# A change to a kernel

A Trainium2 kernel in Tile for eight cores. Each change is traced through the code before it is run; then its result is given, and at the end why.

## The inputs

From the reference program:

~~~python
D_MODEL = 1024
BATCH = 1
SEQ = 4096
DEPTH = 1
MIX_WIDTH = D_MODEL
CONV_WIDTH = MIX_WIDTH // 2
ATTN_HEADS = 8
HEAD_DIM = (MIX_WIDTH - CONV_WIDTH) // ATTN_HEADS
ATTN_WIDTH = ATTN_HEADS * HEAD_DIM
CONV_K = 3
DILATED_CONFIGS = ((128, 1), (512, 4), (2048, 16))
Q_BLOCK = 128
NUM_BUCKETS = 32
MAX_DISTANCE = 1024
EPS = 1e-6
NEG = -1e30
kernel_name = "hybrid_shortconv_dilated_attn_block"
_drawn_inputs = setup_float32
def setup_float32(seed: int = 0) -> dict:
    key = jax.random.key(0)
    ks = jax.random.split(key, 9)
    proj_cols = 4 * CONV_WIDTH + 4 * ATTN_WIDTH
    x = jax.random.normal(ks[0], (BATCH, SEQ, D_MODEL), jnp.float32)
    norm_w = 1.0 + 0.05 * jax.random.normal(ks[1], (D_MODEL,), jnp.float32)
    w_in = jax.random.normal(ks[2], (D_MODEL, proj_cols), jnp.float32) * D_MODEL ** -0.5
    conv_w = jax.random.normal(ks[3], (CONV_K, CONV_WIDTH), jnp.float32) * CONV_K ** -0.5
    conv_b = 0.01 * jax.random.normal(ks[4], (CONV_WIDTH,), jnp.float32)
    q_norm_w = 1.0 + 0.05 * jax.random.normal(ks[5], (HEAD_DIM,), jnp.float32)
    k_norm_w = 1.0 + 0.05 * jax.random.normal(ks[6], (HEAD_DIM,), jnp.float32)
    rel_bias = 0.5 * jax.random.normal(ks[7], (NUM_BUCKETS, ATTN_HEADS), jnp.float32)
    w_out = jax.random.normal(ks[8], (MIX_WIDTH, D_MODEL), jnp.float32) * MIX_WIDTH ** -0.5
    return {"x": x, "norm_w": norm_w, "w_in": w_in, "conv_w": conv_w, "conv_b": conv_b,
            "q_norm_w": q_norm_w, "k_norm_w": k_norm_w, "rel_bias": rel_bias, "w_out": w_out}
def setup_float32(seed=0):
    import zlib
    import numpy as np
    out = dict(_drawn_inputs(seed))
    spreads = {}
    factors = {'conv_b': 8.0, 'q_norm_w': 8.0, 'k_norm_w': 8.0, 'rel_bias': 3.227}
    for name, (base, spread) in spreads.items():
        noise = np.random.default_rng([zlib.crc32(name.encode()), seed]).standard_normal(out[name].shape)
        drawn = base * np.exp(spread * noise) if base else spread * noise
        out[name] = __import__('jax').numpy.asarray(drawn.astype(out[name].dtype))
    for name, factor in factors.items():
        out[name] = (out[name] * factor).astype(out[name].dtype)
    return out
def setup_inputs():
    return {k: jnp.asarray(v).astype(jnp.bfloat16) for k, v in setup_float32(0).items()}
~~~

## The kernel

This version passes the check below.

~~~python
import contextlib
import math
import numpy as np
import concourse.bass as bass
from concourse import mybir
F32 = mybir.dt.float32
F16 = mybir.dt.float16
BF16 = mybir.dt.bfloat16
ACT = mybir.ActivationFunctionType
ALU = mybir.AluOpType
ALL = [list(range(8))]
NEG = -1e30
EPS = 1e-6
DIL = (1, 4, 16)
def input_shard_spec():
    return {}
def _bucket(rel):
    n = np.abs(rel)
    nf = np.maximum(n, 1).astype(np.float32)
    large = 8 + (np.log(nf / np.float32(8)) / np.float32(math.log(128.0)) * np.float32(8)).astype(np.int32)
    large = np.minimum(large, 15)
    return np.where(rel > 0, 16, 0) + np.where(n < 8, n, large)
def _consts():
    onehot = np.zeros((33, 3, 512), np.float32)
    for g, d in enumerate(DIL):
        for i in range(512):
            rel = i - 255
            if abs(rel) <= 64:
                onehot[int(_bucket(np.array(rel * d))), g, i] = 1.0
            else:
                onehot[32, g, i] = NEG
    p = np.arange(128)
    sel = np.zeros((128, 40, 128), np.float32)
    s = 0
    for d in (4, 16):
        w = 128 // d
        for r in range(d):
            sel[:, s, :] = (p[None, :] % d == r) & (p[None, :] // d == p[:, None] % w)
            s += 1
    for d in (4, 16):
        w = 128 // d
        for t in range(d):
            sel[:, s, :] = (p[None, :] // w == t) & (p[None, :] % w == p[:, None] // d)
            s += 1
    msk = np.zeros((128, 40), np.float32)
    msk[:, 0:4] = p[:, None] // 32 == np.arange(4)[None]
    msk[:, 4:20] = p[:, None] // 8 == np.arange(16)[None]
    msk[:, 20:24] = p[:, None] % 4 == np.arange(4)[None]
    msk[:, 24:40] = p[:, None] % 16 == np.arange(16)[None]
    blk = np.kron(np.eye(2), np.ones((64, 64))) / 64.0
    return onehot, sel, msk, blk
def kernel(tc, ins, outs):
    nc = tc.nc
    import ml_dtypes
    from concourse.libnrt import PhysicalAddress, get_dma_mask_from_physical, logical_to_physical_core_id
    bf = ml_dtypes.bfloat16
    xf = ins["x"].rearrange("b s d -> (b s) d")
    outf = outs[0].rearrange("b s d -> (b s) d")
    onehot_np, sel_np, msk_np, blk_np = _consts()
    hm_np = np.ones((8, 8, 1), np.float32)
    hm_np[0, 0] = 0.0
    hm_np[7, 7] = 0.0
    blob_np = np.concatenate([np.eye(128), blk_np, msk_np], axis=1)
    c_blob = nc.inline_tensor(blob_np.astype(bf), name="c_blob")
    c_onehot = nc.inline_tensor(onehot_np.astype(bf).reshape(33, 1536), name="c_onehot")
    c_sel = nc.inline_tensor(sel_np.astype(bf).reshape(128, 40 * 128), name="c_sel")
    c_hm = nc.inline_tensor(hm_np, name="c_hm")
    bline = nc.dram_tensor("bline", [3, 128 * 512 + 512], BF16)
    vdram = nc.dram_tensor("vdram", [4096, 64], F16)
    KB = 1024
    ET = mybir.EngineType
    pid = nc.partition_id()
    first = pid == 0
    nc.scalar.preload_act_table_set("natural_log_exp_and_others")
    with (
        tc.sbuf_pool(name="const", bufs=1) as cp,
        tc.sbuf_pool(name="ovl", bufs=1) as op,
        tc.sbuf_pool(name="work", bufs=2) as wp,
        tc.psum_pool(name="ps", bufs=4) as pp,
        contextlib.ExitStack() as stack,
    ):
        stack.enter_context(tc.manual_schedule(engines={ET.PE, ET.Activation, ET.DVE, ET.Pool, ET.SP}))
        xs = cp.tile([128, 4, 1024], BF16, name="xs")
        def load_x(j):
            nc.sync.dma_start(out=xs[:, j, :], in_=xf[bass.ds(pid * 128 + 1024 * j, 128), :])
        load_x(0)
        load_x(1)
        zero = cp.tile([128, 512], BF16, name="zero")
        nc.vector.memset(zero[:], 0.0)
        epsb = cp.tile([128, 1], F32, name="epsb")
        nc.vector.memset(epsb[:], EPS)
        nw8 = cp.tile([8, 128], BF16, name="nw8")
        nc.scalar.dma_start(out=nw8[:], in_=ins["norm_w"].rearrange("(k p) -> k p", p=128))
        blob = cp.tile([128, 296], BF16, name="blob")
        nc.scalar.dma_start(out=blob[:], in_=c_blob[:, :])
        blk, msk = blob[:, 128:256], blob[:, 256:296]
        rb = cp.tile([33, 1], BF16, name="rb")
        nc.vector.memset(rb[:], 1.0)
        nc.gpsimd.dma_start(out=rb[0:32, :], in_=ins["rel_bias"][:, bass.ds(pid, 1)], allow_slow_non_contiguous=True)
        small = cp.tile([128, 2], BF16, name="small")
        nc.gpsimd.dma_start(out=small[0:64, 0:1], in_=ins["q_norm_w"].rearrange("(c o) -> c o", o=1))
        nc.gpsimd.dma_start(out=small[64:128, 0:1], in_=ins["k_norm_w"].rearrange("(c o) -> c o", o=1))
        onehot = op.tile([33, 3, 512], BF16, name="onehot", offset=104 * KB)
        nc.gpsimd.dma_start(out=onehot[:], in_=c_onehot.rearrange("k (g w) -> k g w", g=3))
        ident = cp.tile([128, 128], F16, name="ident")
        nc.vector.tensor_copy(out=ident[:], in_=blob[:, 0:128])
        wsrc = ins["w_in"].rearrange("(k p) c -> p k c", p=128)
        wsec = {}
        def load_sec(name, sec, off):
            wsec[name] = op.tile([128, 8, 512], BF16, name="w" + name, offset=off)
            nc.sync.dma_start(out=wsec[name][:], in_=wsrc[:, :, 512 * sec : 512 * sec + 512])
        wqk = op.tile([128, 8, 2, 512], BF16, name="wqk", offset=0)
        def load_qk(hh, k0, k1):
            for s in range(2):
                c0 = 2048 + 512 * s + 256 * hh
                nc.sync.dma_start(out=wqk[:, k0:k1, s, 256 * hh : 256 * hh + 256], in_=wsrc[:, k0:k1, c0 : c0 + 256])
        load_qk(0, 0, 4)
        load_x(2)
        load_qk(0, 4, 8)
        load_x(3)
        load_qk(1, 0, 8)
        xh = cp.tile([8, 1024], BF16, name="xh")
        nc.sync.dma_start(out=xh[0:1, :], in_=xf[bass.ds((pid * 128 + 4095) & 4095, 1), :])
        nc.sync.dma_start(out=xh[1:4, :], in_=xf[1023 : 1023 + 3072, :].rearrange("(j r) d -> j r d", j=3)[:, bass.ds(pid * 128, 1), :])
        nc.sync.dma_start(out=xh[4:7, :], in_=xf[128 : 128 + 3072, :].rearrange("(j r) d -> j r d", j=3)[:, bass.ds(pid * 128, 1), :])
        nc.sync.dma_start(out=xh[7:8, :], in_=xf[bass.ds((pid * 128 + 3200) & 4095, 1), :])
        hm = cp.tile([8, 1], F32, name="hm")
        nc.sync.dma_start(out=hm[:], in_=c_hm[bass.ds(pid, 1), :, :].rearrange("o r c -> (o r) c"))
        cwr = cp.tile([16, 128], BF16, name="cwr")
        nc.sync.dma_start(out=cwr[0:12, :], in_=ins["conv_w"].rearrange("t (b c) -> (t b) c", c=128))
        nc.sync.dma_start(out=cwr[12:16, :], in_=ins["conv_b"].rearrange("(b c) -> b c", c=128))
        load_sec("v", 6, 16 * KB)
        load_sec("u", 0, 48 * KB)
        load_sec("gc", 2, 56 * KB)
        load_sec("za", 7, 24 * KB)
        load_sec("zc", 3, 32 * KB)
        load_sec("gb", 1, 40 * KB)
        sel = cp.tile([128, 40, 128], BF16, name="sel")
        woc = cp.tile([128, 4, 1024], BF16, name="woc")
        warm = pp.tile([128, 512], F32, name="O", bufs=2)
        def dummies(n):
            for i in range(n):
                nc.tensor.matmul(warm[:], zero[:, 0:128], zero[:], start=True, stop=True, skip_group_check=True)
        dummies(14)
        nwT = cp.tile([128, 8], F32, name="nwT")
        pw = pp.tile([128, 8], BF16, name="mm", bufs=2)
        nc.tensor.transpose(pw[:], nw8[:], blob[0:8, 0:8])
        hT = op.tile([128, 8, 4, 128], F16, name="hT", offset=96 * KB)
        hTh = cp.tile([128, 8, 8], F16, name="hTh")
        vs = op.tile([128, 8, 4, 64], F16, name="vs", offset=72 * KB)
        def norm_scale(src, n):
            ss = wp.tile([128, 1], F32, name="ss", bufs=4)
            junk = wp.tile([128, 1024], BF16, name="junk", tag="X2", bufs=1)
            nc.scalar.activation(out=junk[0:n, :], in_=src, func=ACT.Square, accum_out=ss[0:n, :])
            lg = wp.tile([128, 1], F32, name="lg", bufs=4)
            nc.scalar.activation(out=lg[0:n, :], in_=ss[0:n, :], func=ACT.Ln, scale=1.0 / 1024, bias=epsb[0:n, :])
            rs = wp.tile([128, 1], F32, name="rs", bufs=4)
            nc.scalar.activation(out=rs[0:n, :], in_=lg[0:n, :], func=ACT.Exp, scale=-0.5)
            return rs
        def norm_mul(src, rs, n, act=False):
            hn = wp.tile([128, 1024], F16, name="hn", tag="hn", bufs=2)
            if act:
                nc.scalar.mul(hn[0:n, :], src, rs[0:n, :])
            else:
                nc.vector.tensor_scalar(out=hn[0:n, :], in0=src, scalar1=rs[0:n, :], scalar2=None, op0=ALU.mult)
            return hn
        def v_proj(j):
            ps = pp.tile([128, 512], F32, name="s")
            for k in range(8):
                nc.tensor.matmul(ps[:], hT[:, k, j, :], wsec["v"][:, k, :], start=(k == 0), stop=(k == 7))
            return ps
        def v_out(j, ps):
            nc.scalar.copy(out=vs[:, :, j, :], in_=ps[:].rearrange("p (h e) -> p h e", h=8))
        qkp = {}
        def qk_part(h, j0, nj, k0=0, k1=8):
            if h not in qkp:
                qkp[h] = pp.tile([128, 512], F32, name="mm", bufs=2) if h % 2 else pp.tile([128, 512], F32, name="s")
            for k in range(k0, k1):
                for s in range(2):
                    nc.tensor.matmul(qkp[h][64 * s : 64 * s + 64, 128 * j0 : 128 * j0 + 128 * nj], wqk[:, k, s, 64 * h : 64 * h + 64],
                                     hT[:, k, j0 : j0 + nj, :], start=(k == 0), stop=(k == 7))
        def transposed(j):
            pt = pp.tile([128, 8, 128], F16, name="s")
            for k in range(8):
                nc.tensor.transpose(pt[:, k, :], hns[j][:, 128 * k : 128 * k + 128], ident[:])
            return pt
        rss, hns = {}, {}
        def hT_out(j, pt):
            nc.vector.tensor_tensor(out=hT[:, :, j, :], in0=pt[:], in1=nwT[:].unsqueeze(2).to_broadcast((128, 8, 128)), op=ALU.mult)
        def stats(j, act=False):
            rss[j] = norm_scale(xs[:, j, :], 128)
            hns[j] = norm_mul(xs[:, j, :], rss[j], 128, act=act)
        stats(0)
        nc.vector.tensor_copy(out=nwT[:], in_=pw[:])
        hT_out(0, transposed(0))
        stats(1, act=True)
        dummies(3)
        for h in range(2):
            qk_part(h, 0, 1, 0, 4)
        hT_out(1, transposed(1))
        for h in range(2, 4):
            qk_part(h, 0, 1, 0, 4)
        stats(2)
        for h in range(4):
            qk_part(h, 0, 1, 4, 8)
        pt = transposed(2)
        stats(3)
        hT_out(2, pt)
        for h in range(2):
            qk_part(h, 1, 1)
        pt = transposed(3)
        for h in range(2, 4):
            qk_part(h, 1, 1)
        hT_out(3, pt)
        for h in range(4):
            qk_part(h, 2, 1)
        nrm = cp.tile([128, 1], F32, name="nrm")
        nc.vector.tensor_copy(out=nrm[:], in_=small[:, 0:1])
        nc.vector.tensor_scalar(out=nrm[0:64, :], in0=nrm[0:64, :], scalar1=0.125, scalar2=None, op0=ALU.mult)
        qks = op.tile([128, 4, 8, 128], F16, name="qks", offset=64 * KB)
        lhsb = cp.tile([33, 128], BF16, name="lhsb")
        bl = op.tile([128, 3, 512], BF16, name="bl", offset=107 * KB)
        tab = cp.tile([128, 3, 384], BF16, name="tab")
        cw = cp.tile([128, 16], F32, name="cw")
        def qk_proj(h):
            if h < 4:
                qk_part(h, 3, 1)
            else:
                qk_part(h, 0, 4)
            ps = qkp[h]
            sq = wp.tile([128, 512], BF16, name="sq", bufs=3)
            nc.scalar.activation(out=sq[:], in_=ps[:], func=ACT.Square)
            return ps, sq
        def qk_norm(h, ps, sq):
            pn = pp.tile([128, 512], F32, name="O", bufs=2)
            nc.tensor.matmul(pn[:], blk, sq[:], start=True, stop=True)
            lg = wp.tile([128, 512], F32, name="f5", tag="f5", bufs=5)
            nc.scalar.activation(out=lg[:], in_=pn[:], func=ACT.Ln, bias=epsb[:])
            rs = wp.tile([128, 512], F32, name="f5", tag="f5", bufs=5)
            nc.scalar.activation(out=rs[:], in_=lg[:], func=ACT.Exp, scale=-0.5)
            nc.vector.scalar_tensor_tensor(out=qks[:, :, h, :], in0=ps[:].rearrange("p (j t) -> p j t", j=4), scalar=nrm[:],
                                           in1=rs[:].rearrange("p (j t) -> p j t", j=4),
                                           op0=ALU.mult, op1=ALU.mult)
        def bias_line(g):
            if g == 0:
                nc.vector.tensor_copy(out=lhsb[:], in_=rb[:].to_broadcast((33, 128)))
            pb = pp.tile([128, 512], F32, name="s")
            nc.tensor.matmul(pb[:], lhsb[:], onehot[:, g, :], start=True, stop=True)
            nc.vector.tensor_copy(out=bl[:, g, :], in_=pb[:])
        pend = []
        for h in range(8):
            pend.append((h, *qk_proj(h)))
            if h in (2, 4, 6, 7):
                for _ in range(2 if h < 7 else 1):
                    qk_norm(*pend.pop(0))
            if h < 3:
                bias_line(h)
            elif h == 3:
                nc.sync.dma_start(out=bline[:, 0 : 128 * 512].rearrange("g (q w) -> q g w", w=512), in_=bl[:])
                rsh = norm_scale(xh[:], 8)
                nc.vector.tensor_tensor(out=rsh[0:8, :], in0=rsh[0:8, :], in1=hm[:], op=ALU.mult)
                hnh = norm_mul(xh[:], rsh, 8)
            elif h == 5:
                pt = pp.tile([128, 8, 8], F16, name="s")
                for k in range(8):
                    nc.tensor.transpose(pt[:, k, :], hnh[0:8, 128 * k : 128 * k + 128], ident[0:8, 0:8])
                nc.vector.tensor_tensor(out=hTh[:], in0=pt[:], in1=nwT[:].unsqueeze(2).to_broadcast((128, 8, 8)), op=ALU.mult)
            elif h == 6:
                nc.sync.dma_start(out=tab[:], in_=bline[:, 127 : 127 + 128 * 511].rearrange("g (q w) -> q g w", w=511)[:, :, 0:384])
                pw = pp.tile([128, 16], F32, name="s")
                nc.tensor.matmul(pw[:], cwr[:], ident[0:16, 0:16], start=True, stop=True)
                nc.vector.tensor_scalar(out=cw[:], in0=pw[:], scalar1=0.5, scalar2=None, op0=ALU.mult)
        NT = {0: 32, 1: 8, 2: 2}
        def tiles_of(half):
            return {
                0: [(0, 0, 16 * half + t) for t in range(16)],
                1: [(1, r, 4 * half + t) for r in range(4) for t in range(4)],
                2: [(2, r, half) for r in range(16)],
            }
        def start_of(g, pi):
            return min(max(2 * pi - 1, 0), 2 * NT[g] - 4)
        asil = cp.tile([128, 8, 2, 128], BF16, name="asil")
        pc = cp.tile([128, 4, 4, 130], BF16, name="pc")
        yc = cp.tile([128, 4, 512], BF16, name="yc")
        v4s = "p (j t) -> p j t"
        us = {}
        tcv = cp.tile([128, 4, 512], BF16, name="tcv")
        def posts(name, cb, ps):
            if name in ("za", "zc"):
                th = wp.tile([128, 512], F32, name="f5", tag="f5", bufs=5)
                out = asil[:, 2 * cb : 2 * cb + 2, :, :].rearrange("p h f t -> p (h f t)") if name == "za" else yc[:, cb, :]
                return [(1, lambda: nc.scalar.activation(out=th[:], in_=ps[:], func=ACT.Tanh, scale=0.5)),
                        (11, lambda: nc.vector.scalar_tensor_tensor(out=out, in0=th[:], scalar=1.0, in1=ps[:], op0=ALU.add, op1=ALU.mult))]
            if name == "gb":
                return [(2, lambda: nc.vector.tensor_tensor(out=yc[:, cb, :], in0=ps[:], in1=yc[:, cb, :], op=ALU.mult))]
            if name == "u":
                us[cb] = wp.tile([128, 512], F32, name="f5", tag="f5", bufs=5)
                if cb % 2:
                    return [(2, lambda: nc.scalar.copy(out=us[cb][:], in_=ps[:]))]
                return [(2, lambda: nc.vector.tensor_copy(out=us[cb][:], in_=ps[:]))]
            if name == "gc":
                return [(2, lambda: nc.vector.tensor_tensor(out=pc[:, cb, :, 1:129], in0=ps[:].rearrange(v4s, j=4),
                                                            in1=us[cb][:].rearrange(v4s, j=4), op=ALU.mult))]
        def conv(cb):
            t = wp.tile([128, 4, 128], F32, name="cv", tag="hn", bufs=2)
            nc.gpsimd.tensor_scalar(out=t[:], in0=pc[:, cb, :, 1:129], scalar1=cw[:, 4 + cb : 5 + cb], scalar2=cw[:, 12 + cb : 13 + cb],
                                    op0=ALU.mult, op1=ALU.add)
            for off, tap in ((0, 0), (2, 8)):
                t2 = wp.tile([128, 4, 128], F32, name="cv2", tag="hn", bufs=2)
                nc.gpsimd.tensor_scalar(out=t2[:], in0=pc[:, cb, :, off : off + 128], scalar1=cw[:, tap + cb : tap + cb + 1], scalar2=1.0,
                                        op0=ALU.mult, op1=ALU.mult)
                out = t[:] if off == 0 else tcv[:, cb, :].rearrange(v4s, j=4)
                nc.gpsimd.tensor_tensor(out=out, in0=t[:], in1=t2[:], op=ALU.add)
        def conv_gate(cb):
            nc.vector.tensor_tensor(out=yc[:, cb, :], in0=yc[:, cb, :], in1=tcv[:, cb, :], op=ALU.mult)
        cnt = [0]
        def projections(items):
            late = []
            def tick():
                for e in late:
                    e[0] -= 1
                for e in [e for e in late if e[0] <= 0]:
                    late.remove(e)
                    e[1]()
            for name, cb in items:
                if name == "halo":
                    ph = pp.tile([128, 2, 4, 2, 4], F32, name="O", bufs=2)
                    for s, nm_ in enumerate(("u", "gc")):
                        for c in range(4):
                            for k in range(8):
                                nc.tensor.matmul(ph[:, s, c, :, :], wsec[nm_][:, k, 128 * c : 128 * c + 128], hTh[:, k, :],
                                                 start=(k == 0), stop=(k == 7))
                            tick()
                            yield
                    uh = wp.tile([128, 4, 2, 4], F32, name="uh", bufs=1)
                    late.append([3, lambda: nc.vector.tensor_copy(out=uh[:], in_=ph[:, 0])])
                    late.append([4, lambda: nc.vector.tensor_tensor(out=pc[:, :, :, 0:130:129].rearrange("p b j s -> p b s j"), in0=ph[:, 1],
                                                                    in1=uh[:], op=ALU.mult)])
                    continue
                cnt[0] += 1
                ps = pp.tile([128, 512], F32, name=("mm", "mm", "O")[cnt[0] % 3], bufs=2)
                if name == "za":
                    for hh in range(2):
                        for k in range(8):
                            for jj in range(2):
                                c0 = 64 * (2 * cb + hh)
                                nc.tensor.matmul(ps[64 * jj : 64 * jj + 64, 256 * hh : 256 * hh + 256], wsec["za"][:, k, c0 : c0 + 64],
                                                 hT[:, k, jj::2, :], start=(k == 0), stop=(k == 7))
                            if k % 2:
                                tick()
                                if (hh, k) != (1, 7):
                                    yield
                    late += [list(e) for e in posts(name, cb, ps)]
                    yield
                    continue
                for k in range(8):
                    nc.tensor.matmul(ps[:], wsec[name][:, k, 128 * cb : 128 * cb + 128], hT[:, k, :, :], start=(k == 0), stop=(k == 7))
                    tick()
                    if k < 7:
                        yield
                late += [list(e) for e in posts(name, cb, ps)]
                yield
            while late:
                tick()
                yield
        side = projections([(nm_, c) for nm_ in ("u",) for c in range(4)] + [("halo", 0)]
                           + [(nm_, c) for nm_ in ("gc", "za", "zc", "gb") for c in range(4)])
        def run(gen, n):
            for _ in range(n):
                if next(gen, gen) is gen:
                    break
        vp = v_proj(0)
        qk_norm(*pend.pop(0))
        qkT = op.tile([128, 4096], F16, name="qkT", offset=80 * KB)
        with tc.collective(replica_groups=ALL, shared_outs=[qkT[:]], sems=1, stream="qk") as cc:
            inc = 0
            for j in range(4):
                inc += cc.remote_dma_broadcast_einops(
                    qkT[:, 1024 * j : 1024 * j + 1024].rearrange("p (r t) -> p r t", r=8), qks[:, j, :, :], remote_sem=cc.sems[0],
                    rearrange="R p S t -> S p R t")
            cc.wait_inc(cc.sems[0], inc, acquire=[qkT[:]])
        qksw = op.tile([128, 4096], F16, name="qksw", offset=88 * KB)
        nc.sync.dma_start(out=qksw[0:64, :], in_=qkT[64:128, :])
        v_out(0, vp)
        for j in range(1, 4):
            vp = v_proj(j)
            if j == 3:
                nc.scalar.dma_start(out=qksw[64:128, :], in_=qkT[0:64, :])
            v_out(j, vp)
        with tc.collective(replica_groups=ALL, shared_outs=[vdram[:, :]], sems=1, stream="v") as cc:
            inc = cc.remote_dma_broadcast_einops(
                vdram.rearrange("(j r t) e -> t r j e", j=4, r=8), vs[:], remote_sem=cc.sems[0], rearrange="R t S j e -> S t R j e")
            cc.wait_inc(cc.sems[0], inc, acquire=[vdram[:, :]])
        run(side, 17)
        nc.sync.dma_start(out=sel[:], in_=c_sel.rearrange("p (s q) -> p s q", s=40))
        nc.sync.dma_start(out=woc[:], in_=ins["w_out"][0:512, :].rearrange("(b p) n -> p b n", p=128))
        va = [qkT[:].rearrange("p (i d) -> p d i", d=d) for d in DIL]
        vb = [qksw[:].rearrange("p (i d) -> p d i", d=d) for d in DIL]
        P, NM, DN = {}, {}, {}
        def scores(half, steps):
            tl = tiles_of(half)
            for g in range(3):
                P[half, g] = op.tile([128, 16, 256], F16, name=f"P{half}{g}", offset=(((16, 8, 0), (24, 56, 48))[half][g]) * KB)
            nm = NM[half] = wp.tile([128, 3, 16], F32, name="nm")
            dn = DN[half] = wp.tile([128, 3, 16], F32, name="dn")
            for g in (2, 1, 0):
                for i0 in range(0, 16, 4):
                    banks = [pp.tile([128, 2, 256], F32, name="s") for _ in range(2)]
                    off = {}
                    for i in range(i0, i0 + 4):
                        _, r, pi = tl[g][i]
                        s = start_of(g, pi)
                        qs, ks = slice(128 * pi, 128 * pi + 128), slice(64 * s, 64 * s + 256)
                        ps = banks[i % 2][:, (i - i0) // 2, :]
                        if i % 2 == 0:
                            nc.tensor.matmul(ps, va[g][0:64, r, qs], vb[g][0:64, r, ks], start=True, stop=True)
                        else:
                            nc.tensor.matmul(ps, vb[g][64:128, r, qs], va[g][64:128, r, ks], start=True, stop=True)
                        off[i] = 128 - (128 * pi - 64 * s)
                    for i in range(i0, i0 + 4):
                        sp = wp.tile([128, 256], F32, name="sp", bufs=7)
                        nc.vector.tensor_tensor_reduce(out=sp[:], in0=banks[i % 2][:, (i - i0) // 2, :], in1=tab[:, g, off[i] : off[i] + 256], scale=-1.0,
                                                       scalar=3e38, op0=ALU.add, op1=ALU.min, accum_out=nm[:, g, i : i + 1])
                        nc.scalar.activation(out=P[half, g][:, i, :], in_=sp[:], func=ACT.Exp, scale=-1.0, bias=nm[:, g, i : i + 1],
                                             accum_out=dn[:, g, i : i + 1])
                        if i % 2:
                            steps(8 * (2 - g) + i // 2)
        vt = {}
        def load_v():
            v1o = op.tile([128, 31, 64], F16, name="v1o", offset=64 * KB)
            nc.sync.dma_start(out=v1o[:], in_=vdram[64 : 64 + 31 * 128, :].rearrange("(n p) e -> p n e", p=128))
            for n in range(31):
                vt[(0, 0, 2 * n + 1)] = v1o[:, n, :]
            v1e = op.tile([128, 4, 64], F16, name="v1e", offset=64 * KB + 3968)
            nc.sync.dma_start(out=v1e[:, 0:2, :], in_=vdram[0:256, :].rearrange("(n p) e -> p n e", p=128))
            nc.sync.dma_start(out=v1e[:, 2:4, :], in_=vdram[4096 - 256 : 4096, :].rearrange("(n p) e -> p n e", p=128))
            for i, n in enumerate((0, 2, 60, 62)):
                vt[(0, 0, n)] = v1e[:, i, :]
            v4 = op.tile([128, 15, 4, 64], F16, name="v4", offset=64 * KB + 4480)
            nc.sync.dma_start(out=v4[:, 0:8, :, :].rearrange("p n r e -> p n (r e)"), in_=vdram.rearrange("(n p r) e -> p n (r e)", p=128, r=4))
            nc.sync.dma_start(out=v4[:, 8:15, :, :].rearrange("p n r e -> p n (r e)"),
                              in_=vdram[256 : 256 + 7 * 512, :].rearrange("(n p r) e -> p n (r e)", p=128, r=4))
            for r in range(4):
                for n in range(8):
                    vt[(1, r, 2 * n)] = v4[:, n, r, :]
                for n in range(7):
                    vt[(1, r, 2 * n + 1)] = v4[:, 8 + n, r, :]
            v16 = op.tile([128, 2, 16, 64], F16, name="v16", offset=64 * KB + 12160)
            nc.sync.dma_start(out=v16[:].rearrange("p n d e -> p n (d e)"), in_=vdram.rearrange("(n p d) e -> p n (d e)", n=2, d=16))
            for n in range(2):
                for r in range(16):
                    vt[(2, r, 2 * n)] = v16[:, n, r, :]
        COM = {}
        def weights_a(half, g):
            nm, dn = NM[half], DN[half]
            if half not in COM:
                COM[half] = wp.tile([128, 3, 2, 16], F32, name="com")
            com = COM[half]
            eng = nc.gpsimd if g == 2 else nc.vector
            d, m0, s0 = ((4, 0, 0), (16, 4, 4))[g - 1]
            n = 16 // d
            st = wp.tile([128, d, 4, n], BF16, name=f"st{g}")
            for q, src in ((0, nm), (2, dn)):
                sv = src[:, g, :].rearrange("p (r n) -> p r n", n=n)
                eng.tensor_copy(out=st[:, :, q, :], in_=sv)
                eng.tensor_tensor(out=st[:, :, q + 1, :], in0=sv, in1=st[:, :, q, :], op=ALU.subtract)
            X = wp.tile([128, d, 4 * n, d], BF16, name=f"X{g}", tag=f"X{g}", bufs=1)
            eng.tensor_tensor(
                out=X[:],
                in0=st[:].rearrange("p r q n -> p r (q n)").unsqueeze(3).to_broadcast((128, d, 4 * n, d)),
                in1=msk[:, m0 : m0 + d].unsqueeze(1).unsqueeze(1).to_broadcast((128, d, 4 * n, d)),
                op=ALU.mult)
            yield
            pm = pp.tile([128, 64], F32, name="s")
            for r in range(d):
                nc.tensor.matmul(pm[:], sel[:, s0 + r, :], X[:, r, :, :].rearrange("p q t -> p (q t)"),
                                 start=(r == 0), stop=(r == d - 1))
            yield
            lo = wp.tile([128, 64], F32, name="lo")
            nc.vector.tensor_copy(out=lo[:], in_=pm[:])
            lov = lo[:].rearrange("p (a b n) -> p a b n", a=2, b=2)
            nc.vector.tensor_tensor(out=com[:, g, :, :], in0=lov[:, :, 0, :], in1=lov[:, :, 1, :], op=ALU.add)
            yield
        WG = {}
        def weights_b(half):
            nm, dn, com = NM[half], DN[half], COM[half]
            eng = nc.vector if half else nc.gpsimd
            nc.vector.tensor_copy(out=com[:, 0, 0, :], in_=nm[:, 0, :])
            nM = wp.tile([128, 16], F32, name="nM")
            nc.vector.tensor_tensor(out=nM[:], in0=com[:, 0, 0, :], in1=com[:, 1, 0, :], op=ALU.min)
            nc.vector.tensor_tensor(out=nM[:], in0=nM[:], in1=com[:, 2, 0, :], op=ALU.min)
            ew = wp.tile([128, 3, 16], F32, name="ew")
            nc.vector.tensor_tensor(out=ew[:], in0=nM[:].unsqueeze(1).to_broadcast((128, 3, 16)), in1=com[:, :, 0, :], op=ALU.subtract)
            nc.scalar.activation(out=ew[:], in_=ew[:], func=ACT.Exp)
            yield
            eng.tensor_copy(out=com[:, 0, 1, :], in_=dn[:, 0, :])
            zt = wp.tile([128, 3, 16], F32, name="zt")
            eng.tensor_tensor(out=zt[:], in0=ew[:], in1=com[:, :, 1, :], op=ALU.mult)
            zs = wp.tile([128, 16], F32, name="zs")
            eng.tensor_tensor(out=zs[:], in0=zt[:, 0, :], in1=zt[:, 1, :], op=ALU.add)
            eng.tensor_tensor(out=zs[:], in0=zs[:], in1=zt[:, 2, :], op=ALU.add)
            eng.tensor_tensor(out=zs[:], in0=zs[:], in1=zs[:], op=ALU.add)
            yield
            nc.vector.reciprocal(zs[:], zs[:])
            wg = wp.tile([128, 3, 16], F32, name="wg")
            eng.tensor_tensor(out=wg[:, 0, :], in0=ew[:, 0, :], in1=zs[:], op=ALU.mult)
            w16 = wp.tile([128, 2, 16], F16, name="w16")
            eng.tensor_tensor(out=w16[:], in0=ew[:, 1:3, :], in1=zs[:].unsqueeze(1).to_broadcast((128, 2, 16)), op=ALU.mult)
            yy = {}
            for g, d, m0, s0 in ((1, 4, 20, 20), (2, 16, 24, 24)):
                npair = 16 // d
                X = yy[g] = wp.tile([128, d, d, npair], F16, name=f"Y{g}", bufs=1)
                src = w16[:, g - 1, :].rearrange("p (n t) -> p t n", t=d)
                eng.tensor_tensor(
                    out=X[:],
                    in0=src.unsqueeze(2).to_broadcast((128, d, d, npair)),
                    in1=msk[:, m0 : m0 + d].unsqueeze(1).unsqueeze(3).to_broadcast((128, d, d, npair)),
                    op=ALU.mult)
            yield
            pm = pp.tile([128, 2, 16], F32, name="s")
            for g, d, m0, s0 in ((1, 4, 20, 20), (2, 16, 24, 24)):
                for t in range(d):
                    nc.tensor.matmul(pm[:, g - 1, :], sel[:, s0 + t, :], yy[g][:, t, :, :].rearrange("p r n -> p (r n)"),
                                     start=(t == 0), stop=(t == d - 1))
            yield
            nc.vector.tensor_copy(out=wg[:, 1:3, :], in_=pm[:])
            WG[half] = wg
            yield
        def groups_of(half):
            groups = [(0, [t0, t0 + 8, t0 + 1, t0 + 9]) for t0 in (0, 2, 4, 6)]
            groups += [(1, [4 * r, 4 * r + 2, 4 * r + 1, 4 * r + 3]) for r in range(4)]
            groups += [(2, list(range(4 * q, 4 * q + 4))) for q in range(4)]
            return groups
        units = [(half, gi) for half in range(2) for gi in range(12)]
        PTS, OS, started = {}, {}, {}
        def att_scale(u, engs):
            half, gi = units[u]
            g, idx = groups_of(half)[gi]
            wg = WG[half]
            for n, i in enumerate(idx):
                pslice, w1 = P[half, g][:, i, :], wg[:, g, i : i + 1]
                e = engs[n % len(engs)]
                if e == "P":
                    nc.gpsimd.tensor_scalar(out=pslice, in0=pslice, scalar1=w1, scalar2=1.0, op0=ALU.mult, op1=ALU.mult)
                elif e == "D":
                    nc.vector.tensor_scalar(out=pslice, in0=pslice, scalar1=w1, scalar2=None, op0=ALU.mult)
                else:
                    nc.scalar.mul(pslice, pslice, w1)
        def att_T(u):
            half, gi = units[u]
            g, idx = groups_of(half)[gi]
            pt = pp.tile([128, 4, 2, 128], F16, name="s")
            for n, i in enumerate(idx):
                for c in range(2):
                    nc.tensor.transpose(pt[:, n, c, :], P[half, g][:, i, 128 * c : 128 * c + 128], ident[:])
            PT = PTS[u] = wp.tile([128, 4, 2, 128], F16, name="PT", tag="f5", bufs=5)
            if u % 2:
                nc.vector.tensor_copy(out=PT[:], in_=pt[:])
            else:
                nc.scalar.copy(out=PT[:], in_=pt[:])
        def att_PV(u):
            half, gi = units[u]
            tl = tiles_of(half)
            g, idx = groups_of(half)[gi]
            if gi == 0:
                OS[half] = [pp.tile([128, 512], F32, name="O", bufs=2) for _ in range(2)]
                started[half] = set()
            O, PT, beg = OS[half], PTS[u], started[half]
            for n0 in (0, 2):
                for c in range(2):
                    for n in (n0, n0 + 1):
                        i = idx[n]
                        _, r, pi = tl[g][i]
                        lhs = vt[(g, r, start_of(g, pi) + 2 * c)]
                        if g == 0:
                            jj, b = i // 8, (i % 8) // 4
                            parts = [(jj, b, O[b][64 * jj : 64 * jj + 64, 128 * (i % 4) : 128 * (i % 4) + 128], slice(0, 128))]
                        elif g == 1:
                            jj, b = (i % 4) // 2, i % 2
                            parts = [(jj, b, O[b][64 * jj : 64 * jj + 64, :].rearrange("p (i d) -> p d i", d=4)[:, r, :], slice(0, 128))]
                        else:
                            parts = [(jj, b, O[b][64 * jj : 64 * jj + 64, :].rearrange("p (i d) -> p d i", d=16)[:, r, :],
                                      slice(64 * jj + 32 * b, 64 * jj + 32 * b + 32)) for b in range(2) for jj in range(2)]
                        for jj, b, o_ap, cs in parts:
                            nc.tensor.matmul(o_ap, lhs, PT[:, n, c, cs], start=((jj, b) not in beg), stop=True, skip_group_check=True)
                            beg.add((jj, b))
        def chip(arm):
            rank = arm.logical % 8
            phys = [logical_to_physical_core_id(arm.logical - rank + r, arm.node_id_4) for r in range(8)]
            pas = [PhysicalAddress.from_phys(p, node_id=arm.node_id_4) for p in phys]
            return rank, phys, pas
        YR, YA, PA, RES = {}, {}, {}, {}
        CC, GAT, exch = {}, {}, contextlib.ExitStack()
        def exchange(half):
            offs = ((80, 88, 96, 104), (0, 8, 16, 80))[half]
            GAT[half] = [op.tile([128, 7, 512], BF16, name=f"gat{half}{i}", offset=offs[i] * KB) for i in range(4)]
            YR[half] = wp.tile([128, 8, 128], BF16, name="yr", bufs=1)
            CC[half] = exch.enter_context(tc.collective(replica_groups=ALL, shared_outs=[YR[half][:]] + [g_[:] for g_ in GAT[half]], sems=5,
                                                        stream=f"x{half}"))
        def y_send(half):
            ysend = wp.tile([128, 2, 512], BF16, name="ysend", bufs=1)
            nc.scalar.copy(out=ysend[:, 0, :], in_=OS[half][0][:])
            nc.vector.tensor_copy(out=ysend[:, 1, :], in_=OS[half][1][:])
            cc, yr = CC[half], YR[half]
            inc = cc.remote_dma_broadcast_einops(yr[:], ysend[:].rearrange("p b (r t) -> p (b r) t", r=4), remote_sem=cc.sems[4],
                                                 rearrange="R p S t -> S p R t")
            cc.wait_inc(cc.sems[4], inc, acquire=[yr[:]])
        def y_gate(half):
            ya = YA[half] = wp.tile([128, 8, 128], BF16, name="ya", bufs=1)
            for b in range(2):
                nc.vector.tensor_tensor(out=ya[:, 4 * b : 4 * b + 4, :], in0=YR[half][:, 4 * b : 4 * b + 4, :],
                                        in1=asil[:, 4 * b : 4 * b + 4, half, :], op=ALU.mult)
        def o_conv(half, i, tag, jjs=(0, 1)):
            w = (512, 256)[half]
            cs = slice(w * i, w * i + w)
            for jj in jjs:
                j = 2 * half + jj
                pa = PA[half, i, jj] = pp.tile([128, 512], F32, name=tag, bufs={"mm": 2, "s": 4, "O": 2}[tag])
                if jj and half:
                    nc.tensor.matmul(pa[:, 0:w], blob[:, 0:128], xs[:, j, cs], start=True, stop=False)
                for cb in range(4):
                    nc.tensor.matmul(pa[:, 0:w], yc[:, cb, 128 * j : 128 * j + 128], woc[:, cb, cs], start=(jj * half == 0 and cb == 0), stop=False)
        def o_attn(half, i):
            if i == 0:
                RES[half] = wp.tile([128, 4, 512], BF16, name="res", bufs=1)
            w = (512, 256)[half]
            cs = slice(w * i, w * i + w)
            for h in range(8):
                for jj in range(2):
                    rows = slice(64 * jj, 64 * jj + 64)
                    nc.tensor.matmul(PA[half, i, jj][:, 0:w], YA[half][rows, h, :], woa[h // 4][rows, h % 4, cs], start=False, stop=(h == 7))
            out = [RES[0][:, 2 * i + jj, :] if half == 0 else RES[1][:, i, 256 * jj : 256 * jj + 256] for jj in range(2)]
            nc.vector.tensor_tensor(out=out[0], in0=PA[half, i, 0][:, 0:w], in1=xs[:, 2 * half, cs], op=ALU.add)
            if half:
                nc.scalar.copy(out=out[1], in_=PA[half, i, 1][:, 0:w])
            else:
                nc.vector.tensor_tensor(out=out[1], in0=PA[half, i, 1][:, 0:w], in1=xs[:, 1, cs], op=ALU.add)
        def o_send(half):
            cc, gat = CC[half], GAT[half]
            for arm in tc.SwitchCoreId([mybir.EngineType.Pool]):
                rank, phys, pas = chip(arm)
                masks = [get_dma_mask_from_physical(p, phys[0]) for p in phys]
                for i in range(4):
                    if rank:
                        cc.remote_dma(gat[i][:, rank - 1, :], RES[half][:, i, :], remote_sem=cc.sems[i], pid=pas[0].pnc, routing_id=pas[0].rid,
                                      dma_engine_mask=masks[rank])
                    else:
                        cc.wait_inc(cc.sems[i], sum(m.bit_count() for m in masks[1:]), acquire=[gat[i][:]])
            exch.close()
        def o_parts(half, i):
            if half == 0:
                return [(i % 2, slice(512 * (i // 2), 512 * (i // 2) + 512), slice(0, 512))]
            return [(2 + jj, slice(256 * i, 256 * i + 256), slice(256 * jj, 256 * jj + 256)) for jj in range(2)]
        def o_own(half, i, eng):
            for j, cs, ps in o_parts(half, i):
                eng.dma_start(out=outf[1024 * j : 1024 * j + 128, cs], in_=RES[half][:, i, ps], cond=first)
        def o_store(half, i, eng):
            for j, cs, ps in o_parts(half, i):
                eng.dma_start(out=outf[1024 * j + 128 : 1024 * j + 1024, cs].rearrange("(r p) n -> p r n", r=7), in_=GAT[half][i][:, :, ps], cond=first)
        wa = {}
        def steps0(t):
            run(side, 3)
            if t in (9, 17):
                wa[0] = weights_a(0, 2 if t == 9 else 1)
            if t in (9, 14, 16, 17, 20, 22):
                run(wa[0], 1)
            if t in (12, 15, 17, 20):
                conv((12, 15, 17, 20).index(t))
        woa = []
        def load_woa(i):
            w = op.tile([128, 4, 1024], BF16, name=f"woa{i}", offset=(32 + 8 * i) * KB)
            woa.append(w)
            for jj in range(2):
                nc.sync.dma_start(out=w[64 * jj : 64 * jj + 64, :, :],
                                  in_=ins["w_out"][512 + 256 * i : 768 + 256 * i, :].rearrange("(h p) n -> p h n", p=64))
        def steps1(t):
            run(side, 3)
            if t == 0:
                wa[2] = weights_b(0)
            if t in (0, 2, 4, 7, 8):
                run(wa[2], 1)
            if t == 8:
                wa[1] = weights_a(1, 2)
                run(wa[1], 1)
            if t in (17, 19):
                run(wa[1], 1)
            if 9 <= t < 21:
                att_scale(t - 9, "P")
            if t == 18:
                wa[3] = weights_a(1, 1)
            if t in (18, 21, 23):
                run(wa[3], 1)
            if t in (21, 23):
                att_T((t - 21) // 2)
        load_v()
        scores(0, steps0)
        scores(1, steps1)
        run(side, 999)
        load_woa(0)
        load_woa(1)
        wb = weights_b(1)
        for u in range(24):
            if u in (0, 1, 3, 5, 6):
                run(wb, 1)
            if 6 <= u < 10:
                conv_gate(u - 6)
            if 8 <= u < 20:
                att_scale(u + 4, "PDPA" if u < 11 else "DDAD")
            if u % 2 == 0:
                for v in (u + 2, u + 3):
                    if v < 24:
                        att_T(v)
            att_PV(u)
            if u == 11:
                exchange(0)
                y_send(0)
            elif u == 12:
                o_conv(0, 0, "mm")
            elif u == 13:
                o_conv(0, 1, "s", (0,))
                y_gate(0)
                o_attn(0, 0)
                o_conv(0, 1, "s", (1,))
            elif u == 14:
                o_attn(0, 1)
                o_send(0)
                for i in (0, 1):
                    o_own(0, i, nc.sync)
                for i in (0, 1):
                    o_store(0, i, nc.sync)
                for i in (2, 3):
                    o_own(0, i, nc.sync)
                o_store(0, 2, nc.sync)
                exchange(1)
        y_send(1)
        o_store(0, 3, nc.gpsimd)
        o_conv(1, 0, "mm")
        o_conv(1, 1, "s")
        y_gate(1)
        for i in range(4):
            o_attn(1, i)
            o_own(1, i, nc.scalar)
            if i < 2:
                o_conv(1, i + 2, ("s", "O")[i])
        o_send(1)
        for i in range(4):
            o_store(1, i, nc.sync)
~~~

## The check

Each version is built for the chip and then run in the instruction-level simulator with its race detector on. The run must end, and the outputs must be finite and agree with the reference within bounds. A version can fail by a data race, a semaphore race, a deadlock, NaN or inf, wrong values, a read of memory that it has not written, or a refusal by the build. The simulator fills memory that was never written with NaN and refuses most reads of bytes that still belong to an earlier tile. Tile gives a tile its slot at its first write; tiles of one tag take their slots in the order in which the code first writes them, while other ready work may be reordered; a deadlock over slots is found when the kernel is built.

## Change 1, to the kernel above

~~~diff
--- before.py
+++ after.py
@@ -133,8 +133,6 @@
         load_sec("u", 0, 48 * KB)
         load_sec("gc", 2, 56 * KB)
         load_sec("za", 7, 24 * KB)
-        load_sec("zc", 3, 32 * KB)
-        load_sec("gb", 1, 40 * KB)
         sel = cp.tile([128, 40, 128], BF16, name="sel")
         woc = cp.tile([128, 4, 1024], BF16, name="woc")
         warm = pp.tile([128, 512], F32, name="O", bufs=2)
@@ -164,9 +162,9 @@
             else:
                 nc.vector.tensor_scalar(out=hn[0:n, :], in0=src, scalar1=rs[0:n, :], scalar2=None, op0=ALU.mult)
             return hn
-        def v_proj(j):
-            ps = pp.tile([128, 512], F32, name="s")
-            for k in range(8):
+        def v_proj(j, k0=0, k1=8, ps=None):
+            ps = ps or pp.tile([128, 512], F32, name="s")
+            for k in range(k0, k1):
                 nc.tensor.matmul(ps[:], hT[:, k, j, :], wsec["v"][:, k, :], start=(k == 0), stop=(k == 7))
             return ps
         def v_out(j, ps):
@@ -225,6 +223,10 @@
         def qk_proj(h):
             if h < 4:
                 qk_part(h, 3, 1)
+            elif h == 7:
+                qk_part(h, 0, 4, 0, 4)
+                qk_norm(*pend.pop(0))
+                qk_part(h, 0, 4, 4, 8)
             else:
                 qk_part(h, 0, 4)
             ps = qkp[h]
@@ -238,9 +240,10 @@
             nc.scalar.activation(out=lg[:], in_=pn[:], func=ACT.Ln, bias=epsb[:])
             rs = wp.tile([128, 512], F32, name="f5", tag="f5", bufs=5)
             nc.scalar.activation(out=rs[:], in_=lg[:], func=ACT.Exp, scale=-0.5)
-            nc.vector.scalar_tensor_tensor(out=qks[:, :, h, :], in0=ps[:].rearrange("p (j t) -> p j t", j=4), scalar=nrm[:],
-                                           in1=rs[:].rearrange("p (j t) -> p j t", j=4),
-                                           op0=ALU.mult, op1=ALU.mult)
+            for js in (slice(0, 2), slice(2, 4)) if h == 7 else (slice(0, 4),):
+                nc.vector.scalar_tensor_tensor(out=qks[:, js, h, :], in0=ps[:].rearrange("p (j t) -> p j t", j=4)[:, js, :], scalar=nrm[:],
+                                               in1=rs[:].rearrange("p (j t) -> p j t", j=4)[:, js, :],
+                                               op0=ALU.mult, op1=ALU.mult)
         def bias_line(g):
             if g == 0:
                 nc.vector.tensor_copy(out=lhsb[:], in_=rb[:].to_broadcast((33, 128)))
@@ -250,13 +253,14 @@
         pend = []
         for h in range(8):
             pend.append((h, *qk_proj(h)))
-            if h in (2, 4, 6, 7):
-                for _ in range(2 if h < 7 else 1):
+            if h in (2, 4, 6):
+                for _ in range(2):
                     qk_norm(*pend.pop(0))
             if h < 3:
                 bias_line(h)
             elif h == 3:
                 nc.sync.dma_start(out=bline[:, 0 : 128 * 512].rearrange("g (q w) -> q g w", w=512), in_=bl[:])
+                load_sec("zc", 3, 32 * KB)
                 rsh = norm_scale(xh[:], 8)
                 nc.vector.tensor_tensor(out=rsh[0:8, :], in0=rsh[0:8, :], in1=hm[:], op=ALU.mult)
                 hnh = norm_mul(xh[:], rsh, 8)
@@ -300,7 +304,8 @@
                 return [(2, lambda: nc.vector.tensor_copy(out=us[cb][:], in_=ps[:]))]
             if name == "gc":
                 return [(2, lambda: nc.vector.tensor_tensor(out=pc[:, cb, :, 1:129], in0=ps[:].rearrange(v4s, j=4),
-                                                            in1=us[cb][:].rearrange(v4s, j=4), op=ALU.mult))]
+                                                            in1=us[cb][:].rearrange(v4s, j=4), op=ALU.mult)),
+                        (3, lambda: conv(cb))]
         def conv(cb):
             t = wp.tile([128, 4, 128], F32, name="cv", tag="hn", bufs=2)
             nc.gpsimd.tensor_scalar(out=t[:], in0=pc[:, cb, :, 1:129], scalar1=cw[:, 4 + cb : 5 + cb], scalar2=cw[:, 12 + cb : 13 + cb],
@@ -369,30 +374,33 @@
             for _ in range(n):
                 if next(gen, gen) is gen:
                     break
-        vp = v_proj(0)
+        vp = v_proj(0, 0, 3)
         qk_norm(*pend.pop(0))
+        v_proj(0, 3, 8, vp)
         qkT = op.tile([128, 4096], F16, name="qkT", offset=80 * KB)
-        with tc.collective(replica_groups=ALL, shared_outs=[qkT[:]], sems=1, stream="qk") as cc:
-            inc = 0
+        qksw = op.tile([128, 4096], F16, name="qksw", offset=88 * KB)
+        with tc.collective(replica_groups=ALL, shared_outs=[qkT[:]], sems=2, stream="qk") as cc:
+            inc = [0, 0]
             for j in range(4):
-                inc += cc.remote_dma_broadcast_einops(
-                    qkT[:, 1024 * j : 1024 * j + 1024].rearrange("p (r t) -> p r t", r=8), qks[:, j, :, :], remote_sem=cc.sems[0],
+                inc[j // 2] += cc.remote_dma_broadcast_einops(
+                    qkT[:, 1024 * j : 1024 * j + 1024].rearrange("p (r t) -> p r t", r=8), qks[:, j, :, :], remote_sem=cc.sems[j // 2],
                     rearrange="R p S t -> S p R t")
-            cc.wait_inc(cc.sems[0], inc, acquire=[qkT[:]])
-        qksw = op.tile([128, 4096], F16, name="qksw", offset=88 * KB)
-        nc.sync.dma_start(out=qksw[0:64, :], in_=qkT[64:128, :])
+            for i in range(2):
+                cs = slice(2048 * i, 2048 * i + 2048)
+                cc.wait_inc(cc.sems[i], inc[i], acquire=[qkT[:, cs]])
+                nc.sync.dma_start(out=qksw[0:64, cs], in_=qkT[64:128, cs])
+                nc.sync.dma_start(out=qksw[64:128, cs], in_=qkT[0:64, cs])
         v_out(0, vp)
         for j in range(1, 4):
             vp = v_proj(j)
-            if j == 3:
-                nc.scalar.dma_start(out=qksw[64:128, :], in_=qkT[0:64, :])
             v_out(j, vp)
         with tc.collective(replica_groups=ALL, shared_outs=[vdram[:, :]], sems=1, stream="v") as cc:
             inc = cc.remote_dma_broadcast_einops(
                 vdram.rearrange("(j r t) e -> t r j e", j=4, r=8), vs[:], remote_sem=cc.sems[0], rearrange="R t S j e -> S t R j e")
             cc.wait_inc(cc.sems[0], inc, acquire=[vdram[:, :]])
-        run(side, 17)
+        run(side, 4)
         nc.sync.dma_start(out=sel[:], in_=c_sel.rearrange("p (s q) -> p s q", s=40))
+        load_sec("gb", 1, 40 * KB)
         nc.sync.dma_start(out=woc[:], in_=ins["w_out"][0:512, :].rearrange("(b p) n -> p b n", p=128))
         va = [qkT[:].rearrange("p (i d) -> p d i", d=d) for d in DIL]
         vb = [qksw[:].rearrange("p (i d) -> p d i", d=d) for d in DIL]
@@ -664,8 +672,6 @@
                 wa[0] = weights_a(0, 2 if t == 9 else 1)
             if t in (9, 14, 16, 17, 20, 22):
                 run(wa[0], 1)
-            if t in (12, 15, 17, 20):
-                conv((12, 15, 17, 20).index(t))
         woa = []
         def load_woa(i):
             w = op.tile([128, 4, 1024], BF16, name=f"woa{i}", offset=(32 + 8 * i) * KB)
~~~

### Trace

**Step 1. The diff in order.**
- Early `load_sec("zc")` and `load_sec("gb")` leave the SP queue (SBUF 32–40 KB and 40–48 KB).
- `v_proj` gains `k0, k1, ps` (PSUM tag `s`).
- `qk_proj(7)` splits its k loop around a `qk_norm` (tags `mm`, `O`, `f5`).
- `qk_norm` for h=7 writes `qks` in two j halves.
- The h loop no longer pops at 7.
- The zc load moves to h==3.
- `posts("gc")` gains `(3, conv(cb))`; the `conv` calls in `steps0` go.
- `v_proj(0)` is split around the last `qk_norm`.
- The qk collective uses two semaphores and two waits, with four half-width `qksw` DMAs on SP.
- `run(side, 17)` becomes 4, and the gb load follows `sel`.

**Step 2. Who loads zc and gb before use?** `load_sec` sets `wsec[name]` while the code is traced, and `projections` looks up `wsec[name]` only when its loop reaches the item. Yields: u 32, halo 8, gc 32, za 32 (two hh times four), zc 32, gb 32. So zc covers trips 105–136 and gb 137–168. zc is loaded at h==3 and gb right after trip 4. Nothing earlier occupies 32–48 KB (`wqk` is 0–16, v 16–24, za 24–32), so both names and bytes exist before the first read.

**Step 3. Does the popped list stay in step?** At h=2 pend is [0,1,2] and two leave; at h=4 it is [2,3,4], leaving [4]; at h=6 it is [4,5,6], leaving [6]. Inside `qk_proj(7)`, `pend.pop(0)` yields 6, then (7, …) is appended. The later `qk_norm(*pend.pop(0))` gets 7, and nothing pops afterwards. Heads 0–7 are each normalised once.

**Step 4. PSUM in the split accumulations.** `qkp[7]` is an `mm` tile. The `mm` tiles in order are `pw`, qkp1, qkp3, qkp5, qkp7; qkp3 was read at h=4, so a slot is free. k=0 carries `start`, k=7 `stop`; each s writes its own 64 partitions. Between k=3 and k=4 the matmul into `pn` goes to an `O` tile, another bank, and the Trainium skill's PSUM page says a `first_mm` clears only the bank it targets, so the partial sum survives. The same holds for `vp` in `s` with `pn` for head 7 after k=2. `v_proj(0, 3, 8, vp)` relies on `ps or pp.tile(...)`; a tile object is ordinarily true in Python, though its class is not printed. `pn` for head 6 needs sq6, whose Square was emitted at h=6, so no cycle with PE order arises.

**Step 5. Half writes of `qks`.** `for js in (slice(0, 2), slice(2, 4)) if h == 7 else (slice(0, 4),)` parses as a choice of tuples. Output `qks[:, js, 7, :]`, in0 and in1 are each [128,2,128]; in0 alone is a PSUM tensor, and `nrm` is a [128,1] scalar. All start at partition 0, so the Vector operands are legal. Together they cover j 0–3.

**Step 6. The two-semaphore collective: can a wait pass early?** j=0,1 add to `inc[0]` on `cc.sems[0]`, j=2,3 to `inc[1]` on `cc.sems[1]`. Writes land in columns 1024j to 1024j+1023, so semaphore 0 covers 0–2047 and semaphore 1 covers 2048–4095. `cs` for i=0 is 0–2047, for i=1 2048–4095. Each wait asks for the whole sum of its own semaphore, so no increment from the other half can fill it. The count is therefore tied to exactly the bytes acquired.

**Step 7. Reading inside the open collective.** Peers may still write columns 2048–4095 while the first `qksw` DMA reads 0–2047: disjoint bytes. The y path of the kernel already reads `YR` in `y_gate` before `exch.close()`, after `wait_inc(..., acquire=[yr[:]])`, so use after acquire inside the context is an existing form. Acquiring a column slice instead of a whole shared output is new; the builder's handling is not printed. `qksw` at 88–96 KB abuts `qkT` (80–88) and `hT` (96–104) without overlap, and its four pieces cover both partition halves and all columns. All sends precede both waits in the code, so no core waits for data it has not tried to send itself.

**Step 8. Does the slower side stream collide with `P` over weights?** After scores(0): 4+72 = 76 trips. `P[1,2]` lies at 48 KB over u, whose last matmul (halo) is trip 40. `P[1,1]` at 56 KB lies over gc, finished at trip 72. `P[1,0]` at 24 KB lies over za, finished at trip 104; its first write comes after t=15, at trip 76+48 = 124. Four trips separate the gc end from scores(1), enough since only matmuls read the weights. After t=23 the count is 148; `run(side, 999)` empties gb before `load_woa` reuses 32–48 KB.

**Step 9. Is conv's input complete?** The halo ends at trip 40, and its late entries write `uh` at tick 43 and `pc` columns 0 and 129 at tick 44. gc0 ends at 48, its product goes at tick 50, conv(0) at 51. Then 59, 67 and 75 for cb 1–3. In `steps0` that means t=15, 18, 20 and 23. `cw` was written at h==6. The closure binds `cb` per call of `posts`, and `conv` is defined before the first tick. conv(0) to conv(3) each run once; `conv_gate` at u=6 reads `tcv` far later.

**Step 10. Slots of `hn` and `f5`.** A conv writes `t`, `t2`, then a second `t2`; with two bufs the third takes the slot freed by the first add, and the last user before conv, `hnh`, ended at h==5. For `f5`, us0–3 are four live tiles until ticks 50–74; the first za `th` is at tick 81. At t=21 (trip 142) PT0 meets only zc3's `th`, which is read at tick 147, inside t=23. Then PT0–PT3 make four. Five slots suffice.

**Step 11. PSUM `mm`/`O` in the stream.** za0 (cnt 9, `mm`) is last read at tick 91; the third `mm` tile after it in use, cnt 12, starts at trip 97. Tick spacing inside the stream is unchanged by fewer initial trips. gb0 and gb3 hold `O` (cnt 17, 20); their posts are emitted before `att_PV(0)` asks for two `O` tiles, so no cycle arises.

**Step 12. Engine neighbours.** Pool keeps `weights_a(0, 2)` at t=9 ahead of conv(0) at t=15, so `X2` for the PE at t=14 is not behind anything that needs it. On SP, the zc load sits between the `bline` write and the `tab` read, neither of which it touches; the gb load follows `sel`, before `load_v`. The removed scalar DMA carried only the second `qksw` half, now on SP.

**Step 13. Weighing.** No step ended in a fault. The riskiest new access is the SP read of `qkT[:, cs]` while the other half is still arriving; it is closed by `cc.wait_inc(cc.sems[i], inc[i], acquire=[qkT[:, cs]])` with a semaphore for each half. The remaining doubt is the builder's treatment of a partial acquire. The forecast is a pass.

Verdict before the run: it passes the check (chance of passing: 83 in 100).

### Result

The version passed the check.

## Why change 1 passed

A near version read memory that it had not written, or went out of bounds:

~~~text
concourse.bass_interp.WorkerFailure: Worker process crashed during simulation: 1 (exit code 1), 2 (exit code 1), 3 (exit code 1), 4 (exit code 1), 5 (exit code 1), 6 (exit code 1), 7 (exit code 1), 8 (exit code 1)
Worker 1 raised RuntimeError: Attempt to read data for sbuf tensor pc_706 (id: 84) accessed memory that's uninitialized
(The other workers' errors are in this exception's `raised`, and on stderr.)
~~~

From that version to this one:

~~~diff
--- before.py
+++ after.py
@@ -305,5 +305,6 @@
             if name == "gc":
                 return [(2, lambda: nc.vector.tensor_tensor(out=pc[:, cb, :, 1:129], in0=ps[:].rearrange(v4s, j=4),
-                                                            in1=us[cb][:].rearrange(v4s, j=4), op=ALU.mult))]
+                                                            in1=us[cb][:].rearrange(v4s, j=4), op=ALU.mult)),
+                        (3, lambda: conv(cb))]
         def conv(cb):
             t = wp.tile([128, 4, 128], F32, name="cv", tag="hn", bufs=2)
@@ -672,6 +673,4 @@
             if t in (9, 14, 16, 17, 20, 22):
                 run(wa[0], 1)
-            if t in (14, 18, 21, 23):
-                conv((14, 18, 21, 23).index(t))
         woa = []
         def load_woa(i):
~~~

The change is most fragile in the order of `conv` after the `gc` product, because `run(side, 17)` became `run(side, 4)` and the side stream runs 13 trips behind.

The counts come from the code. `u` takes trips 1–32, the halo 33–40, and `gc` block 0 takes 41–48. Its post `(2, ...)` writes `pc[:, 0, :, 1:129]` at tick 50.

The near version differs only in where `conv` is called. It ran `conv((14, 18, 21, 23).index(t))` after `run(side, 3)`. At t=14, 4 + 3·15 = 49 trips have run, so `conv(0)` is emitted one tick before its input is written. The message names `pc_706` as uninitialized; it does not name the instruction, but only `conv` reads `pc`, and only `conv(0)` was called before its product. The other three calls were late enough: 61, 70 and 76 trips against products at ticks 58, 66 and 74.

Here `(3, lambda: conv(cb))` sits in the same post list as the product, so each `conv` follows its own product by one tick (51, 59, 67, 75), whatever the initial trip count. The halo columns 0 and 129 come at tick 44, before any of them. The rule applied, that a read needs an earlier write, is the check's, and the message reports its breach.

The trace in hindsight. Step 9 decided it: product at tick 50, `conv(0)` at 51, and the near version's 49 trips agree with that count.

Two details are false, neither affecting the outcome. Step 8: "whose last matmul (halo) is trip 40"; the halo reads `u` at trips 33–36, and 37–40 read `gc`. Step 11: "the third `mm` tile after it in use, cnt 12"; after cnt 9 come cnt 10 and cnt 12, so it is the second.

Step 4 guessed at the truth value of `ps or pp.tile(...)`, and steps 7 and 13 left open `acquire=[qkT[:, cs]]`. The pass shows that the builder and simulator accept both in this kernel; the chip was not run.

To carry over. When a change shortens a generator's head start, recount the tick of each producer against every consumer called at a fixed step. A consumer queued in the producer's own post list with a later delay needs no such recount.
